# A change to a kernel

A Trainium2 kernel in Tile. Each change is traced through the code before it is run; then its result is given, and at the end why.

## The inputs

From the reference program:

~~~python
D_MODEL = 2048
BATCH = 1
SEQ = 256
DEPTH = 2
CHUNK = 64
Q_BLOCK = 128
NORM_EPS = 1e-6
A_HEADS = 8
A_HEAD_DIM = 128
IDX_HEADS = 16
IDX_DIM = 64
TOPK_MAX = 256
POOL_WINDOWS = (2, 4, 8, 16)
POOL_GROUP = 256
POOL_WIDTH = POOL_GROUP * len(POOL_WINDOWS)
C_HEADS = 8
Q_LORA = 512
KV_LORA = 256
QK_NOPE = 128
QK_ROPE = 64
V_HEAD = 128
ROPE_THETA = 10000.0
LRU_WIDTH = 1024
LRU_BLOCKS = 8
LRU_CONV = 4
LRU_C = 8.0
D_FF = 4096
FFN_CONV = 3
A_WIDTH = A_HEADS * A_HEAD_DIM
AB_IN = 3 * A_WIDTH + IDX_HEADS * IDX_DIM + IDX_DIM + IDX_HEADS + POOL_WIDTH
AB_OUT = A_WIDTH + POOL_WIDTH
CD_IN = Q_LORA + KV_LORA + QK_ROPE + 2 * LRU_WIDTH
CD_OUT = C_HEADS * V_HEAD + LRU_WIDTH
N_EVEN = (DEPTH + 1) // 2
N_ODD = DEPTH // 2
kernel_name = 'hybrid_dsa_pool_mla_rglru_convffn'
~~~

The reference program's inputs, by name, type and shape:

~~~text
x: float32 [1, 256, 2048]
positions: int32 [1, 256]
mix_pre_g: float32 [2, 2048]
mix_post_g: float32 [2, 2048]
ffn_pre_g: float32 [2, 2048]
ffn_post_g: float32 [2, 2048]
ffn_up: float32 [2, 2048, 8192]
ffn_conv_w: float32 [2, 3, 8192]
ffn_conv_b: float32 [2, 8192]
ffn_down: float32 [2, 4096, 2048]
ab_w_in: float32 [1, 2048, 5200]
pool_w: float32 [1, 4, 256, 256]
pool_b: float32 [1, 4, 256]
pool_scale: float32 [1, 1024]
ab_w_out: float32 [1, 2048, 2048]
cd_w_in: float32 [1, 2048, 2880]
q_norm_g: float32 [1, 512]
w_q_up: float32 [1, 512, 1536]
kv_norm_g: float32 [1, 256]
w_kv_up: float32 [1, 256, 2048]
lru_conv_w: float32 [1, 4, 1024]
lru_conv_b: float32 [1, 1024]
lru_wa: float32 [1, 8, 128, 128]
lru_ba: float32 [1, 1024]
lru_wx: float32 [1, 8, 128, 128]
lru_bx: float32 [1, 1024]
lru_lambda: float32 [1, 1024]
cd_w_out: float32 [1, 2048, 2048]
~~~

## The kernel

This version passes the check below. Parts that the changes do not touch are left out, as marked.

~~~python
import math
from contextlib import ExitStack
import concourse.bass as bass
import concourse.tile as tile
from concourse import mybir
from concourse.masks import make_identity
from concourse._compat import with_exitstack
F32 = mybir.dt.float32
F32R = mybir.dt.float32r
I32 = mybir.dt.int32
AF = mybir.ActivationFunctionType
ALU = mybir.AluOpType
AX = mybir.AxisListType
P = 128
T = 256
D = 2048
KD = D // P
DFF = 4096
EPS = 1e-6
NEG = -1e30
RAWS = 4
PIECES = 5
HP = 400
LP = 500
KEEP_WARM = 4
WARM = 8
HOLD = 3
ROOT = 15
EARLY = 6
SINGLE = 2
LRU_EARLY = 4
AHEAD = 4
BEF = 3
_VECS = [
# ... lines 35 to 39 left out
_COL = {}
# ... lines 41 to 46 left out
NPK = _n + 17
@with_exitstack
def trunk(ctx: ExitStack, tc: tile.TileContext, a: dict, out: bass.AP):
    nc = tc.nc
    cpool = ctx.enter_context(tc.tile_pool(name="cpool", bufs=1))
    hpool = ctx.enter_context(tc.tile_pool(name="hpool", bufs=1))
    wpool = ctx.enter_context(tc.tile_pool(name="wpool", bufs=RAWS))
    spool = ctx.enter_context(tc.tile_pool(name="spool", bufs=1))
    psum = ctx.enter_context(tc.tile_pool(name="psum", bufs=8, space=bass.MemoryType.PSUM))
    cnt = [0]
    def nm(s):
        cnt[0] += 1
        return f"{s}_{cnt[0]}"
    def w1(shape=None, dt=F32):
        return spool.tile(shape or [P, T], dt, tag="w1", name=nm("w1"), bufs=5)
    def w2(shape):
        return spool.tile(shape, F32, tag="w2", name=nm("w2"), bufs=7)
    def acc_bank(shape):
        return psum.tile(shape, F32, tag="ps", name=nm("acc"))
    def ms_bank(shape):
        return psum.tile(shape, F32, tag="ps", name=nm("ms"))
    xT = cpool.tile([P, KD, T], F32, tag="xT", name="xT")
    pk = cpool.tile([P, NPK], F32, tag="pk", name="pk")
    ident = cpool.tile([P, P], F32, tag="ident", name="ident")
    ones = cpool.tile([P, P], F32, tag="ones", name="ones")
    nc.gpsimd.memset(ones, 1.0)
    one1 = cpool.tile([1, 2], F32, tag="one1", name="one1")
    nc.gpsimd.memset(one1, 1.0)
    eps_c = cpool.tile([P, 3], F32, tag="eps", name="eps_c")
# ... lines 76 to 78 left out
    def load_table(after=None):
        def go():
            nc.scalar.activation(eps_c[:, 1:2], eps_c[:, 0:1], AF.Abs_reciprocal_sqrt)
        if after is None:
            go()
        else:
            with tc.issue_after(after.ins):
                go()
    def col(name, vec, i):
        c0, w = _COL[name]
        return pk[:, c0 + vec * w + i:c0 + vec * w + i + 1]
    jobs = []
    state = {"piece": 0, "take": 0, "count": 0, "seq": 0, "hold": 0, "after": (), "stop": 1 << 30}
    def plan(tag, src, cw, ks, n, single=0):
        k0 = 0
        while k0 < ks:
            m = min(n, ks - k0) if k0 >= single else 1
            jobs.append({"tag": tag, "src": src, "k0": k0, "n": m, "cw": cw, "raw": None})
            k0 += m
    def plan2(tag0, src0, tag1, src1, cw, ks, n, single=0):
        i = len(jobs)
        plan(tag0, src0, cw, ks, n, single)
        plan(tag1, src1, cw, ks, n, single)
        m = (len(jobs) - i) // 2
        jobs[i:] = [jobs[i + x % 2 * m + x // 2] for x in range(2 * m)]
    def load_x(k0, k1):
        nc.sync.dma_start(xT[:, k0:k1, :], a["xT"][:, k0:k1, :])
    def emit_dma(j):
        if j["raw"] is None:
            if "x" in j:
                load_x(*j["x"])
            t = wpool.tile([P, j["n"], j["cw"]], F32, tag="wr", name=nm("wr"), bufs=RAWS)
            src = j["src"][j["k0"] * P:(j["k0"] + j["n"]) * P, :]
            nc.sync.dma_start(t, src.rearrange("(k p) c -> p k c", p=P))
            j["raw"] = t
    def emit_piece(j):
        emit_dma(j)
        hi = wpool.tile([P, j["n"], j["cw"]], F32R, tag="wh", name=nm("wh"), bufs=PIECES)
        lo = wpool.tile([P, j["n"], j["cw"]], F32R, tag="wl", name=nm("wl"), bufs=PIECES)
        with ExitStack() as es:
            if state["hold"]:
                for i in state["after"]:
                    es.enter_context(tc.issue_after(i.ins))
                state["hold"] -= 1
            state["act"] = nc.scalar.copy(hi, j["raw"])
            state["dve"] = nc.vector.tensor_tensor(lo, j["raw"], hi.bitcast(F32), op=ALU.subtract)
        j["hi"], j["lo"] = hi, lo
    def behind_pieces(fn):
        with tc.issue_after(state["act"].ins), tc.issue_after(state["dve"].ins):
            return fn()
    def ahead(upto):
        while state["piece"] < min(upto, len(jobs), state["stop"]):
            emit_piece(jobs[state["piece"]])
            state["piece"] += 1
        for j in jobs[state["piece"]:state["piece"] + RAWS - 1]:
            emit_dma(j)
    def take(tag):
        i = state["take"]
        state["take"] += 1
        ahead(i + PIECES - 1)
        j = jobs[i]
        assert j["tag"] == tag, (j["tag"], tag)
        return j["hi"], j["lo"], j["k0"], j["n"]
    queue = []
    def later(pieces, fn):
        state["seq"] += 1
        queue.append((state["count"] + pieces, state["seq"], fn))
    def between(mm):
        state["count"] += 1
        while True:
            due = sorted(q for q in queue if q[0] <= state["count"])
            if not due:
                return
            queue.remove(due[0])
            with tc.issue_after(mm.ins):
                due[0][2]()
    def flush():
        while queue:
            q = min(queue)
            queue.remove(q)
            q[2]()
    F4 = [P] * 4
    WIDE = [(0,), (1,), (2,), (3,)]
    def three(ps, wh, wl, x, k, start, stop):
        nc.tensor.matmul(ps, wh, x.hi(k), start=start, stop=False, skip_group_check=True)
        nc.tensor.matmul(ps, wl, x.hi(k), start=False, stop=False, skip_group_check=True)
        return nc.tensor.matmul(ps, wh, x.lo(k), start=False, stop=stop, skip_group_check=True)
    def product(banks, layout, widths, pieces, x, ks, korder, before_last=None):
        nb = len(layout)
        last = pieces[-1][2] + pieces[-1][3] == ks
        tiles = [(hi, lo, kk, k0 + kk) for hi, lo, k0, n in pieces for kk in range(n)]
        if last:
            groups = [[(t, b) for t in tiles] for b in range(nb)]
        else:
            groups = [[(t, b) for t in tiles for b in range(nb)]]
        for group in groups:
            apart = [(*t, b, slice(P * layout[b][0], P * layout[b][0] + P)) for t, b in group if type(layout[b]) is tuple]
            for hi, lo, kk, i, b, c in apart:
                mm = nc.tensor.matmul(banks[b], hi[:, kk, c], x.both(korder[i] if korder else i), start=i == 0, stop=False,
                                      skip_group_check=True)
            for hi, lo, kk, i, b, c in apart:
                mm = nc.tensor.matmul(banks[b][:, 0, :], lo[:, kk, c], x.hi(korder[i] if korder else i), start=False,
                                      stop=i == ks - 1, skip_group_check=True)
            for (hi, lo, kk, i), b in group:
                if type(layout[b]) is tuple:
                    continue
                if last and before_last is not None and b == nb - 1 and i == tiles[-2][3]:
                    before_last(banks)
                k = korder[i] if korder else i
                for j, m in enumerate(layout[b]):
                    c = slice(P * m, P * m + widths[m])
                    mm = three(banks[b][:widths[m], j, :], hi[:, kk, c], lo[:, kk, c], x, k,
                               i == 0 and j == 0, i == ks - 1 and j == len(layout[b]) - 1)
        for _ in pieces:
            between(mm)
    def chunk(tag, x, ks, widths, korder=None, layout=None, before_last=None):
        n = len(widths)
        if layout is None:
            layout = [list(range(i, min(i + 2, n))) for i in range(0, n, 2)]
        banks = [acc_bank([P, 2, T]) for _ in layout]
        done = 0
        while done < ks:
            pieces = [take(tag)]
            if before_last is not None and done + 2 * pieces[0][3] == ks:
                pieces.append(take(tag))
            product(banks, layout, widths, pieces, x, ks, korder, before_last)
            done += sum(x[3] for x in pieces)
        return banks
    def chunk2(tag0, tag1, x, ks):
        banks = [[make([P, 2, T]) for _ in range(2)] for make in (acc_bank, ms_bank)]
        done = 0
        while done < ks:
            for tag, bk in zip((tag0, tag1), banks):
                piece = take(tag)
                if done == 0:
                    hi, lo, _, n = piece
                    for w, xx in ((hi, x.hi), (lo, x.hi), (hi, x.lo)):
                        for m in range(4):
                            mm = nc.tensor.matmul(bk[m // 2][:, m % 2, :], w[:, 0, P * m:P * m + P], xx(0),
                                             start=w is hi and xx == x.hi and m % 2 == 0, stop=False, skip_group_check=True)
                    if n == 1:
                        between(mm)
                        continue
                    piece = (hi[:, 1:n, :], lo[:, 1:n, :], 1, n - 1)
                product(bk, [[0, 1], [2, 3]], F4, [piece], x, ks, None)
            done = piece[2] + piece[3]
        return banks
    def merge(dst, bank):
        t = w1()
        nc.scalar.copy(t, bank[:, 1, :])
        nc.vector.tensor_tensor(dst, bank[:, 0, :], t, op=ALU.add)
    def tok_chunk(tag, x, ks, cw):
        banks = [acc_bank([P, cw]) for _ in range(2)]
        done = 0
        while done < ks:
            hi, lo, k0, n = take(tag)
            last = done + n == ks
            if last:
                order = [(k, b) for b in range(2) for k in range(n)]
            else:
                order = [(k, b) for k in range(n) for b in range(2)]
            for kk, b in order:
                k = k0 + kk
                xhk, xlk = x.hi(k)[:, b * P:(b + 1) * P], x.lo(k)[:, b * P:(b + 1) * P]
                nc.tensor.matmul(banks[b], xhk, hi[:, kk, :], start=done + kk == 0, stop=False)
                nc.tensor.matmul(banks[b], xhk, lo[:, kk, :], start=False, stop=False)
                mm = nc.tensor.matmul(banks[b], xlk, hi[:, kk, :], start=False, stop=done + kk == ks - 1)
            done += n
            between(mm)
        return banks
    def H(i, dt=F32):
        return hpool.tile([P, 8, T], dt, tag=f"H{i}", name=nm(f"H{i}"))
    def big(idx, dt=F32):
        return [H(i, dt) for i in idx]
    class Halves:
        def __init__(self, idx):
            self.t = [hpool.tile([P, 4, 2, T], F32R, tag=f"H{i}", name=nm(f"H{i}")) for i in idx]
        def hi(self, k):
            return self.t[k // 4][:, k % 4, 0, :]
        def lo(self, k):
            return self.t[k // 4][:, k % 4, 1, :]
        def both(self, k):
            return self.t[k // 4][:, k % 4, :, :]
        def __add__(self, other):
            r = Halves(())
            r.t = self.t + other.t
            return r
    def at(b):
        def f(k, n=None):
            t = b[k // 8]
            return t[:, k % 8, :] if n is None else t[:, k % 8:k % 8 + n, :]
        return f
    def split(src, hi, lo):
        i = nc.scalar.copy(hi, src)
        nc.vector.tensor_tensor(lo, src, hi.bitcast(F32), op=ALU.subtract)
        return i
    def bc(r, n=2):
        return r[:, None, :].to_broadcast([P, n, T])
    def root(ps, n, tag, with_table=None, with_step=None):
        r = spool.tile([P, T], F32, tag=f"r_{tag}", name=nm("rstd"))
        t = w1()
        i = nc.scalar.activation(r, ps, AF.Abs_reciprocal_sqrt, bias=eps_c[:, 0:1], scale=1.0 / n)
        early = with_table(r, i) if with_table else None
        nc.vector.scalar_tensor_tensor(t, r, -0.5 / n, r, op0=ALU.mult, op1=ALU.mult)
        nc.vector.scalar_tensor_tensor(t, ps, n * EPS, t, op0=ALU.add, op1=ALU.mult)
        if with_step:
            with_step(t, early)
        nc.vector.scalar_tensor_tensor(r, t, 1.5, r, op0=ALU.add, op1=ALU.mult)
        return r
    def rstd_from(parts, n, tag):
        ps = ms_bank([P, T])
        for i, s in enumerate(parts):
            nc.tensor.matmul(ps, ones, s, start=i == 0, stop=i == len(parts) - 1)
        return root(ps, n, tag)
    def columns(r, scale=1.0):
        c = spool.tile([P, 2], F32, tag="rcol", name=nm("rcol"), bufs=2)
        ps = ms_bank([P, 2])
        for i in range(2):
            nc.tensor.matmul(ps[:, i:i + 1], r[0:1, i * P:(i + 1) * P], one1[:, 0:1], start=True, stop=True)
        nc.vector.tensor_scalar(c, ps, scale, None, op0=ALU.mult)
        return c
    def x_squares():
        s = spool.tile([P, 2, T], F32, tag="s_pre", name=nm("sq"))
        for k in range(0, KD, 2):
            if k == 0:
                nc.scalar.activation(s, xT[:, 0:2, :], AF.Square)
            else:
                t = w2([P, 2, T])
                nc.scalar.activation(t, xT[:, k:k + 2, :], AF.Square)
                nc.vector.tensor_tensor(s, s, t, op=ALU.add)
        return [s[:, 0, :], s[:, 1, :]]
    def pre(gname, layer, k, x):
        g = col(gname, layer, k)
        i = nc.scalar.activation(x.hi(k), xT[:, k, :], AF.Copy, scale=g)
        return i, nc.vector.scalar_tensor_tensor(x.lo(k), xT[:, k, :], g, x.hi(k).bitcast(F32), op0=ALU.mult, op1=ALU.subtract)
    def squares(parts, k0, st):
        for i, ps in enumerate(parts):
            k = k0 + i
            t = st["s"] if k == 0 else w1()
            sq = nc.scalar.activation(t, ps, AF.Square)
            if k >= KD - 2:
                st["tail"].append(t)
            elif k > 0:
                nc.vector.tensor_tensor(st["s"], st["s"], t, op=ALU.add)
        return sq
    def gained(parts, k0, gname, layer, mg):
        for i, ps in enumerate(parts):
            nc.scalar.activation(mg(k0 + i), ps, AF.Copy, scale=col(gname, layer, k0 + i))
    def residual(mg, st, gname, layer, x):
        wm = ms_bank([P, T])
        for _ in range(KEEP_WARM):
            nc.tensor.matmul(wm, ones, st["tail"][-1], start=True, stop=True)
        first = st["first"]
        def table(r, act):
            u, d = w1(), w1()
            nc.vector.tensor_tensor(u, first[:, 0, :], r, op=ALU.mult)
            nc.vector.tensor_tensor(x.hi(0), u, first[:, 1, :], op=ALU.add)
            nc.gpsimd.tensor_tensor(d, first[:, 1, :], x.hi(0).bitcast(F32), op=ALU.subtract)
            with tc.issue_after(act.ins):
                st["rest"]()
            return u, d
        def low(t, ud):
            u, d = ud
            nc.vector.scalar_tensor_tensor(u, t, 1.5, u, op0=ALU.add, op1=ALU.mult)
            st["low"] = nc.vector.tensor_tensor(x.lo(0), d, u, op=ALU.add)
        rs = root(st["ps"], D, "post", table, low)
        def step(k, n):
            xs = xT[:, k:k + n, :]
            t = w2([P, n, T])
            nc.vector.tensor_tensor(t, mg(k, n), bc(rs, n), op=ALU.mult)
            nc.vector.tensor_tensor(xs, xs, t, op=ALU.add)
            for i in range(max(k, 1), k + n):
                did = pre(gname, layer, i, x)
                if i == 1:
                    state.update(after=did, hold=HOLD, stop=1 << 30)
# ... lines 354 to 363 left out
    def last_sum(pref, layer, o, ks, gname, u, gb):
# ... lines 365 to 373 left out
        ss = spool.tile([P, 2, 4], F32, tag="sm", name="ss", bufs=4)
        pre_b = spool.tile([P, 2], F32, tag="rcol", name=nm("pre"), bufs=2)
        pre_n = spool.tile([P, 2], F32, tag="rcol", name=nm("pre"), bufs=2)
        rs = spool.tile([P, 2], F32, tag="rcs", name="rs")
        tn = spool.tile([P, 2], F32, tag="lz", name="tn")
        def part(c):
            return slice(512 * c, 512 * c + 512)
        def take_out(c, b, bank):
            nc.scalar.activation(w2([P, 512]), bank, AF.Square, accum_out=ss[:, b, c:c + 1])
            nc.vector.tensor_tensor(u[b][:, part(c)], bank, gb[:, part(c)], op=ALU.mult)
# ... lines 384 to 391 left out
        banks = [acc_bank([P, 512]) for _ in range(2)]
        def products(b, tiles):
            for hi, lo, kk, k in tiles:
                xh, xl = o.hi(k)[:, b * P:(b + 1) * P], o.lo(k)[:, b * P:(b + 1) * P]
                nc.tensor.matmul(banks[b], xh, hi[:, kk, :], start=k == 0, stop=False)
                nc.tensor.matmul(banks[b], xh, lo[:, kk, :], start=False, stop=False)
                mm = nc.tensor.matmul(banks[b], xl, hi[:, kk, :], start=False, stop=k == ks - 1)
            return mm
        def last_root(b):
            r, t, s = rs[:, b:b + 1], tn[:, b:b + 1], ss[:, b, 3:4]
            nc.scalar.activation(r, s, AF.Abs_reciprocal_sqrt, bias=pre_b[:, b:b + 1], scale=1.0 / D)
            nc.vector.scalar_tensor_tensor(t, r, -0.5 / D, r, op0=ALU.mult, op1=ALU.mult)
            nc.vector.scalar_tensor_tensor(t, s, pre_n[:, b:b + 1], t, op0=ALU.add, op1=ALU.mult)
            nc.vector.scalar_tensor_tensor(r, t, 1.5, r, op0=ALU.add, op1=ALU.mult)
        def scaled(b, c):
            v = u[b][:, part(c)]
            if c % 2:
                nc.scalar.activation(v, v, AF.Copy, scale=rs[:, b:b + 1])
            else:
                nc.vector.tensor_scalar(v, v, rs[:, b:b + 1], None, op0=ALU.mult)
        def back(b, c):
            pt = ms_bank([P, 4, P])
            for j in range(4):
                nc.tensor.transpose(pt[:, j, :], u[b][:, 512 * c + P * j:512 * c + P * j + P], ident)
            xs = xT[:, 4 * c:4 * c + 4, b * P:(b + 1) * P]
            nc.vector.tensor_tensor(xs, xs, pt, op=ALU.add)
            nc.sync.dma_start(out[:, 4 * c:4 * c + 4, b * P:(b + 1) * P], xs)
        done = 0
        while done < ks - AHEAD:
            hi, lo, k0, n = take(f"{pref}3")
            for kk in range(n):
                for b in range(2):
                    mm = products(b, [(hi, lo, kk, k0 + kk)])
            done += n
            between(mm)
        tiles = []
        while done < ks:
# ... lines 429 to 449 left out
    def head(score_mm, qscale, bias, v_of, oh_, ol_, gap=2, end=None):
        def scores():
            ps = ms_bank([P, 3 * P])
            score_mm(ps)
            s = w2([P, 3 * P])
            mx = spool.tile([P, 8], F32, tag="sm", name=nm("sm"), bufs=4)
            for i, sl in enumerate((S0, S1)):
                nc.vector.scalar_tensor_tensor(s[:, sl], ps[:, sl], qscale[:, i:i + 1], bias[:, sl], op0=ALU.mult, op1=ALU.add)
                nc.vector.tensor_reduce(mx[:, i:i + 1], s[:, sl], op=ALU.max, axis=AX.X, negate=True)
            for i, sl in enumerate((S0, S1)):
                nc.scalar.activation(s[:, sl], s[:, sl], AF.Exp, bias=mx[:, i:i + 1], accum_out=mx[:, 2 + i:3 + i])
            nc.vector.reciprocal(mx[:, 4:6], mx[:, 2:4])
            for i, sl in enumerate((S0, S1)):
                nc.scalar.activation(s[:, sl], s[:, sl], AF.Copy, scale=mx[:, 4 + i:5 + i])
            later(gap, lambda: transposes(s))
        def transposes(s):
            pt = ms_bank([P, 3 * P])
            for i in range(3):
                nc.tensor.transpose(pt[:, i * P:(i + 1) * P], s[:, i * P:(i + 1) * P], ident)
            pT = w2([P, 3 * P])
            nc.scalar.copy(pT, pt)
            later(2, lambda: values(pT))
        def values(pT):
            o = ms_bank([P, T])
            nc.tensor.matmul(o, v_of(0), pT[:, 0:T], start=True, stop=False, skip_group_check=True)
            nc.tensor.matmul(o[:, P:T], v_of(1), pT[:, T:], start=False, stop=True, skip_group_check=True)
            i = split(o, oh_, ol_)
            if end is not None:
                end(i)
        return scores
    ab, cd = a["ab_w_in"], a["cd_w_in"]
    AB_Q, AB_K, AB_V, AB_QI, AB_KI, AB_U = 0, 1024, 2048, 3072, 4096, 4176
# ... lines 482 to 486 left out
        def __init__(self, ap, order):
            self.ap, self.order = ap, order
        def __getitem__(self, key):
            k0 = self.order[key[0].start // P] * P
            return self.ap[k0:k0 + key[0].stop - key[0].start, :]
    for c in range(4):
        plan(f"abo{c}", a["ab_w_out"][:, 512 * c:512 * c + 512], 512, 16, 2)
    def plan_ffn(layer):
        up = a["ffn_up"][layer]
        for c in range(8):
            g, v = up[:, 512 * c:512 * c + 512], up[:, DFF + 512 * c:DFF + 512 * c + 512]
            if c == 0:
                plan2(f"g{layer}{c}", g, f"v{layer}{c}", v, 512, 16, 2)
            else:
                plan(f"g{layer}{c}", g, 512, 16, 2)
                plan(f"v{layer}{c}", v, 512, 16, 2)
        for c in range(4):
            plan(f"d{layer}{c}", a["ffn_down"][layer][:, 512 * c:512 * c + 512], 512, 32, 2)
    plan_ffn(0)
    plan2("xl0", cd[:, 832:1344], "xl1", cd[:, 1344:1856], 512, 16, 2)
    plan("cq", cd[:, 0:512], 512, 16, 2)
    plan("ckv", cd[:, 512:832], 320, 16, 2)
    for i in range(2):
        plan(f"qu{i}", a["w_q_up"][:, 768 * i:768 * i + 768], 768, 4, 1)
        for g in (2 * i, 2 * i + 1):
            plan(f"kv{g}", a["w_kv_up"][:, 512 * g:512 * g + 512], 512, 2, 2)
        plan(f"yg{i}", cd[:, 1856 + 512 * i:2368 + 512 * i], 512, 16, 2)
    CD_ORDER = [0, 1, 2, 3, 8, 9, 10, 11, 4, 5, 6, 7, 12, 13, 14, 15]
    for c in range(4):
        plan(f"cdo{c}", _Rows(a["cd_w_out"][:, 512 * c:512 * c + 512], CD_ORDER), 512, 16, 2)
    plan_ffn(1)
    emit_dma(jobs[0])
    nc.scalar.dma_start(pk[:, 0:KD], a["pk"][:, 0:KD])
    nc.scalar.dma_start(xT[:, 0:1, :], a["xT"][:, 0:1, :])
    load_table()
    emit_dma(jobs[1])
    load_x(1, 2)
    for k in range(2, KD, 2):
        jobs[k + 1]["x"] = (k, k + 2)
    for i in range(2, RAWS + 1):
        emit_dma(jobs[i])
    later(8, lambda: nc.sync.dma_start(pk[:, KD:], a["pk"][:, KD:]))
    wm = ms_bank([P, P])
    for _ in range(WARM):
        nc.tensor.matmul(wm, ones, ones, start=True, stop=True)
    make_identity(nc, ident)
    xg = Halves((0, 1, 2, 3))
    def first_pre(k):
        for i in (k, k + 1):
            pre("mix_pre_g", 0, i, xg)
    pre("mix_pre_g", 0, 0, xg)
    ahead(2)
    pre("mix_pre_g", 0, 1, xg)
    ahead(4)
    first_pre(2)
    for k in range(4, KD, 2):
        later(k - 3, lambda k=k: first_pre(k))
    R = {}
    def squared():
        R["sq"] = x_squares()
    def rooted():
        R["rp"] = rstd_from(R.pop("sq") if "sq" in R else x_squares(), D, "pre")
    def raw_evac(banks, dst, k):
        for b, bank in enumerate(banks):
            nc.scalar.copy(dst[:, k + 2 * b:k + 2 * b + 2, :], bank)
    qi = H(6)
    later(12, lambda: behind_pieces(squared))
    first, second = chunk2("qi0", "qi1", xg, 16)
    raw_evac(first + second, qi, 0)
    bki, = chunk("ki", xg, 16, [80])
    ki2 = spool.tile([P, T], F32, tag="krz0", name="ki2")
    wT = spool.tile([P, 2, 16], F32, tag="wT", name="wT")
    def keys():
        rooted()
        rp = R["rp"]
        nc.vector.tensor_tensor(ki2[0:64, :], bki[0:64, 0, :], rp[0:64, :], op=ALU.mult)
        nc.vector.tensor_tensor(ki2[64:P, :], bki[0:64, 0, :], rp[0:64, :], op=ALU.mult)
        wi = w1([16, T])
        nc.vector.tensor_tensor(wi, bki[64:80, 0, :], rp[64:80, :], op=ALU.mult)
        def weights():
            R["rcol"] = columns(rp)
            wps = ms_bank([P, 2, 16])
            for i in range(2):
                nc.tensor.transpose(wps[:, i, :], wi[:, i * P:(i + 1) * P], ident[0:16, 0:16])
            for i in range(2):
                nc.vector.tensor_scalar(wT[:, i, :], wps[:, i, :], R["rcol"][:, i:i + 1], 2.0 ** -5, op0=ALU.mult, op1=ALU.mult)
        later(2, weights)
    later(1, keys)
    score = spool.tile([P, 3 * P], F32, tag="score", name="score")
    def index_pair(h):
        banks = [ms_bank([P, 3 * P]) for _ in range(2)]
        for sl, qs, ks in ((S0, S0, S0), (S1, slice(P, T), slice(0, T))):
            for j, lg in enumerate(banks):
                pr = slice(64 * j, 64 * j + 64)
                nc.tensor.matmul(lg[:, sl], qi[pr, h // 2, qs], ki2[pr, ks], start=True, stop=True)
        for j, lg in enumerate(banks):
            rl = w2([P, 3 * P])
            nc.scalar.activation(rl, lg, AF.Relu)
            for i, sl in enumerate((S0, S1)):
                w = wT[:, i, h + j:h + j + 1]
                if h + j == 0:
                    nc.vector.tensor_scalar(score[:, sl], rl[:, sl], w, None, op0=ALU.mult)
                else:
                    nc.vector.scalar_tensor_tensor(score[:, sl], rl[:, sl], w, score[:, sl], op0=ALU.mult, op1=ALU.add)
    def select():
        nc.gpsimd.memset(score[0:64, 64:128], -3.0e38)
        nc.gpsimd.memset(score[0:64, P + 192:P + 256], -3.0e38)
        for sl in (S0, S1):
            for r in range(8):
                m8 = spool.tile([P, 8], F32, tag="m8", name=nm("m8"), bufs=2)
                nc.vector.max(m8, score[:, sl])
                nc.vector.match_replace(out=score[:, sl], in_to_replace=m8, in_values=score[:, sl], imm_value=-3.4e38)
        nc.vector.tensor_scalar(score, score, -3.39e38, NEG, op0=ALU.is_gt, op1=ALU.mult)
# ... lines 600 to 604 left out
    for i in range(2):
        for b, bank in enumerate(tok_chunk(f"ab{AB_V + 512 * i}", xg, 16, 512)):
            nc.scalar.activation(vv[:, b, 512 * i:512 * i + 512], bank, AF.Copy, scale=R["rcol"][:, b:b + 1])
    rcs = spool.tile([P, 2], F32, tag="rcs", name="rcs")
    nc.vector.tensor_scalar(rcs, R["rcol"], 128 ** -0.5, None, op0=ALU.mult)
    rp = R["rp"]
    q, kk_ = H(4), H(5)
    ao = Halves((8, 9, 10, 11))
    def dsa_scores(h):
        def f(ps):
            nc.tensor.matmul(ps[:, S0], q[:, h, 0:P], kk_[:, h, 0:P], start=True, stop=True)
            nc.tensor.matmul(ps[:, S1], q[:, h, P:T], kk_[:, h, :], start=True, stop=True)
        return f
    def dsa_head(h, end=None):
        return head(dsa_scores(h), rcs, score, lambda b: vv[:, b, P * h:P * h + P], ao.hi(h), ao.lo(h), end=end)
    for i in range(2):
        for m, bank in enumerate(chunk(f"ab{AB_Q + 512 * i}", xg, 16, F4, layout=WIDE)):
            merge(q[:, 4 * i + m, :], bank)
        for m, bank in enumerate(chunk(f"ab{AB_K + 512 * i}", xg, 16, F4, layout=WIDE)):
            merge(kk_[:, 4 * i + m, :], bank)
            if m % 2:
                kp = kk_[:, 4 * i + m - 1:4 * i + m + 1, :]
                nc.vector.tensor_tensor(kp, kp, bc(rp), op=ALU.mult)
        for h in range(4 * i, 4 * i + 4):
            later(2 + 3 * (h % 4), dsa_head(h, load_table if h == 7 else None))
    pw = H(6)
    nc.gpsimd.dma_start(pw, a["pool_w"].rearrange("(k p) d -> p k d", p=P))
    rc0 = _COL["rcount"][0]
    PAD = 16
    def pool_group(g, banks):
# ... lines 635 to 637 left out
        for j in range(2):
            merge(u[:, j, PAD:], banks[j])
        nc.vector.tensor_tensor(u[:, :, PAD:], u[:, :, PAD:], bc(rp), op=ALU.mult)
        s, lo_ = u, 0
        for j in range(g + 1):
# ... lines 643 to 651 left out
        nc.vector.tensor_tensor(pl[:, :, 0:win - 1], pl[:, :, 0:win - 1], u[:, :, PAD:PAD + win - 1], op=ALU.subtract)
        def product():
            for m in range(2):
                o = ms_bank([P, T])
                for k in range(2):
                    nc.tensor.matmul(o, pw[:, 2 * g + k, m * P:(m + 1) * P], pl[:, k, :], start=k == 0, stop=k == 1)
                bt = w1()
                t = 2 * g + m
                nc.vector.tensor_scalar(bt, o, col("pool_b", 0, t), col("pool_scale", 0, t), op0=ALU.add, op1=ALU.mult)
                split(bt, ao.hi(8 + t), ao.lo(8 + t))
        later(3 + g % 2, product)
    for i in range(2):
        banks = chunk(f"ab{AB_U + 512 * i}", xg, 16, F4, layout=WIDE)
        for b in range(2):
            pool_group(2 * i + b, banks[2 * b:2 * b + 2])
    def out_proj(pref, layer, o, ks, gname, mg, then, korder=None):
        st = {"s": spool.tile([P, T], F32, tag="s_post", name=nm("sq")), "tail": []}
        for c in range(3):
            banks = chunk(f"{pref}{c}", o, ks, F4, korder, WIDE)
            parts = [mg(4 * c + m) for m in range(4)]
            for m in range(4):
                merge(parts[m], banks[m])
            squares(parts, 4 * c, st)
            gained(parts, 4 * c, gname, layer, mg)
        if then is not None:
            st["first"] = spool.tile([P, 2, T], F32, tag="s_pre", name=nm("first"))
            for i, src in enumerate((mg(0), xT[:, 0, :])):
                nc.scalar.activation(st["first"][:, i, :], src, AF.Copy, scale=col(*then, 0))
        st["ps"] = ms_bank([P, T])
        def early(banks):
            for m in range(2):
                merge(mg(12 + m), banks[m])
            squares(parts[:2], 12, st)
            nc.tensor.matmul(st["ps"], ones, st["s"], start=True, stop=False)
        state["stop"] = state["take"] + ks // 2 + BEF
        parts = [mg(12), mg(13)]
        banks = chunk(f"{pref}3", o, ks, F4, korder, [(0,), (1,), [2], [3]], early)
        parts += [banks[2][:, 0, :], banks[3][:, 0, :]]
        sq = squares(parts[2:], 14, st)
        for i, t in enumerate(st["tail"]):
            nc.tensor.matmul(st["ps"], ones, t, start=False, stop=i == 1)
        with tc.issue_after(sq.ins):
            gained(parts[:2], 12, gname, layer, mg)
        st["rest"] = lambda: gained(parts[2:], 14, gname, layer, mg)
        return st
    mg = at(big((0, 1)))
    st = out_proj("abo", 0, ao, 16, "mix_post_g", mg, ("ffn_pre_g", 0))
    flush()
    def ffn(layer, mg, st, xgi, hi_, mgi):
        xg = Halves(xgi)
        residual(mg, st, "ffn_pre_g", layer, xg)
        hid = Halves(hi_)
        last = []
        def conv(banks, c, b, half):
            u = w2([P, 2, 2 + T])
            t = w2([P, 2, T])
            nc.gpsimd.memset(u[:, :, 0:2], 0.0)
            if len(banks) == 4:
                for j in range(2):
                    merge(u[:, j, 2:], banks[2 * b + j])
                nc.vector.tensor_tensor(u[:, :, 2:], u[:, :, 2:], bc(R["rp"]), op=ALU.mult)
            else:
                nc.vector.tensor_tensor(u[:, :, 2:], banks[b], bc(R["rp"]), op=ALU.mult)
            for j in range(2):
                i = 32 * half + 4 * c + 2 * b + j
                cw = [col("ffn_conv_w", 3 * layer + x, i) for x in range(3)]
                nc.scalar.activation(t[:, j, :], u[:, j, 2:], AF.Identity, scale=cw[2], bias=col("ffn_conv_b", layer, i))
                nc.vector.scalar_tensor_tensor(t[:, j, :], u[:, j, 1:1 + T], cw[1], t[:, j, :], op0=ALU.mult, op1=ALU.add)
                nc.vector.scalar_tensor_tensor(t[:, j, :], u[:, j, 0:T], cw[0], t[:, j, :], op0=ALU.mult, op1=ALU.add)
            return t
        for c in range(8):
            if c == 0:
                later(ROOT, rooted)
                gb, vb = chunk2(f"g{layer}{c}", f"v{layer}{c}", xg, 16)
            else:
                gb = chunk(f"g{layer}{c}", xg, 16, F4, layout=WIDE)
            gates = []
            for b in range(2):
                t = conv(gb, c, b, 0)
                nc.scalar.activation(t, t, AF.Gelu_apprx_tanh)
                gates.append(t)
            if c:
                vb = chunk(f"v{layer}{c}", xg, 16, F4, layout=WIDE)
            for b in range(2):
                t = conv(vb, c, b, 1)
# ... lines 737 to 745 left out
        mg2 = at(big(mgi))
        st2 = out_proj(f"d{layer}", layer, hid, 32, "ffn_post_g", mg2, ("mix_pre_g", 1) if layer == 0 else None)
        return mg2, st2
    cs = spool.tile([P, 2, T], F32, tag="cs", name="cs")
    cosb, sinb = cs[:, 0, :], cs[:, 1, :]
    lam = spool.tile([P, 8], F32, tag="lam", name="lam")
    lz = spool.tile([P, 8], F32, tag="lz", name="lz")
    lw = spool.tile([P, 8], F32, tag="lw", name="lw")
    def tables():
# ... lines 755 to 775 left out
        MAGIC = 1.5 * 2.0 ** 23
# ... lines 777 to 786 left out
            nc.vector.tensor_scalar(kf, ang, 1.0 / per, None, op0=ALU.mult)
            nc.vector.tensor_scalar(kf, kf, MAGIC, None, op0=ALU.add)
            nc.vector.tensor_scalar(kf, kf, MAGIC, None, op0=ALU.subtract)
            for c in (c1, c2, c3):
                nc.vector.scalar_tensor_tensor(ang, kf, -c, ang, op0=ALU.mult, op1=ALU.add)
        reduce_by(2048.0)
        reduce_by(1.0)
        PI_IN = 3.1415925
        nc.vector.tensor_scalar(ang, ang, PI_IN, -PI_IN, op0=ALU.min, op1=ALU.max)
        nc.scalar.activation(sinb, ang, AF.Sin)
        nc.vector.scalar_tensor_tensor(ang, ang, -1.0, ang, op0=ALU.mult, op1=ALU.max)
        nc.vector.tensor_scalar(ang, ang, -1.0, math.pi / 2, op0=ALU.mult, op1=ALU.add)
        load_table(nc.scalar.activation(cosb, ang, AF.Sin))
    mg, st = ffn(0, mg, st, (2, 3, 4, 5), (6, 7, 8, 9, 10, 11, 0, 1), (2, 3))
    xg = Halves((4, 5, 6, 10))
    residual(mg, st, "mix_pre_g", 1, xg)
    gw = H(9)
    gwv = gw.rearrange("p k t -> p (k t)").rearrange("p (x n d) -> p x n d", x=2, n=8)
    nc.gpsimd.dma_start(gwv[:, 0], a["lru_wa"].rearrange("(n p) d -> p n d", p=P))
    nc.gpsimd.dma_start(gwv[:, 1], a["lru_wx"].rearrange("(n p) d -> p n d", p=P))
    hl = H(11)
    def lru_conv(bank, k):
        u = w2([P, 2, 3 + T])
        nc.gpsimd.memset(u[:, :, 0:3], 0.0)
        nc.vector.tensor_tensor(u[:, :, 3:], bank, bc(R["rp"]), op=ALU.mult)
        for j in range(2):
            i = k + j
            cw = [col("lru_conv_w", x, i) for x in range(4)]
            xc = hl[:, i, :]
            nc.scalar.activation(xc, u[:, j, 3:], AF.Identity, scale=cw[3], bias=col("lru_conv_b", 0, i))
            for x in (2, 1, 0):
                nc.vector.scalar_tensor_tensor(xc, u[:, j, x:x + T], cw[x], xc, op0=ALU.mult, op1=ALU.add)
    gth, gin = H(2), H(3)
    def lru_gates(k):
        for x, (bias, dst) in enumerate((("lru_ba", gth), ("lru_bx", gin))):
            gp = ms_bank([P, 2, T])
            for j in range(2):
                nc.tensor.matmul(gp[:, j, :], gwv[:, x, k + j, :], hl[:, k + j, :], start=True, stop=True)
            for j in range(2):
                nc.scalar.activation(dst[:, k + j, :], gp[:, j, :], AF.Sigmoid, bias=col(bias, 0, k + j))
        for j in range(2):
            nc.scalar.activation(gth[:, k + j, :], gth[:, k + j, :], AF.Tanh, scale=lam[:, k + j:k + j + 1])
    def low(fn, k):
        with tc.high_priority(offset=-LP):
            fn(k)
    def lru_pair(k):
        xc, th, gi = (t[:, k:k + 2, :] for t in (hl, gth, gin))
        t = w2([P, 2, T])
        nc.scalar.activation(t, th, AF.Abs_reciprocal_sqrt, scale=-1.0, bias=1.0)
        nc.scalar.activation(t, t, AF.Square)
        nc.vector.tensor_tensor(xc, xc, gi, op=ALU.mult)
        nc.vector.scalar_tensor_tensor(gi, th, -1.0, t, op0=ALU.add, op1=ALU.mult)
        nc.vector.scalar_tensor_tensor(t, gi, 2.0, t, op0=ALU.add, op1=ALU.mult)
        nc.vector.tensor_tensor(xc, xc, t, op=ALU.mult)
        nc.vector.scalar_tensor_tensor(gi, th, 1.0, t, op0=ALU.add, op1=ALU.mult)
        nc.scalar.activation(t, th, AF.Abs_reciprocal_sqrt, scale=-2.0 ** 96, bias=tiny_c)
        nc.vector.tensor_tensor(th, th, t, op=ALU.mult)
        nc.vector.scalar_tensor_tensor(t, th, 2.0 ** 95, t, op0=ALU.mult, op1=ALU.mult)
        nc.vector.scalar_tensor_tensor(t, t, 1.5, th, op0=ALU.add, op1=ALU.mult)
        nc.vector.scalar_tensor_tensor(xc, t, -2.0 ** 49, xc, op0=ALU.mult, op1=ALU.mult)
        for j in range(2):
            nc.vector.tensor_tensor_scan(hl[:, k + j, :], gi[:, j, :], xc[:, j, :], 0.0, op0=ALU.mult, op1=ALU.add)
    later(ROOT, rooted)
    first, second = chunk2("xl0", "xl1", xg, 16)
    rp = R["rp"]
    for k in range(0, 8, 2):
        lru_conv((first + second)[k // 2], k)
    for k in range(0, 8, 2):
        later((3, 4, 7, 8)[k // 2], lambda k=k: lru_gates(k))
        if k < LRU_EARLY:
            later((6, 8, 11, 14)[k // 2], lambda k=k: low(lru_pair, k))
    cbias = spool.tile([P, 3 * P], F32, tag="score", name="cbias")
    nc.gpsimd.memset(cbias, 0.0)
    nc.gpsimd.memset(cbias[0:64, 64:128], NEG)
    nc.gpsimd.memset(cbias[0:64, P + 192:P + 256], NEG)
    cq = Halves((0,))
    ckv = Halves((1,))
    def latent(banks, n, gname, c, size, rtag):
        s = spool.tile([P, T], F32, tag="s_post", name=nm("sq"))
        for b in range(n // 2):
            t = w2([P, 2, T])
            nc.vector.tensor_tensor(t, banks[b], bc(rp), op=ALU.mult)
            for j in range(2):
                k = 2 * b + j
                g = col(gname, 0, k)
                nc.scalar.activation(c.hi(k), t[:, j, :], AF.Copy, scale=g)
                nc.vector.scalar_tensor_tensor(c.lo(k), t[:, j, :], g, c.hi(k).bitcast(F32), op0=ALU.mult, op1=ALU.subtract)
                if k == 0:
                    nc.scalar.activation(s, t[:, j, :], AF.Square)
                else:
                    t2 = w1()
                    nc.scalar.activation(t2, t[:, j, :], AF.Square)
                    i = nc.vector.tensor_tensor(s, s, t2, op=ALU.add)
        R["latent"] = i
        def root():
            R[rtag] = rstd_from([s], size, rtag)
        return root
    bq = chunk("cq", xg, 16, F4)
    with tc.high_priority(offset=HP):
        later(4, latent(bq, 4, "q_norm_g", cq, 512, "post"))
    bkv = chunk("ckv", xg, 16, [P, P, 64])
    with tc.high_priority(offset=HP):
        later(2, latent(bkv, 2, "kv_norm_g", ckv, 256, "kv"))
    for k in range(LRU_EARLY, 8, 2):
        with tc.issue_after(R["latent"].ins):
            low(lru_pair, k)
    krz = [spool.tile([P, T], F32, tag=f"krz{i}", name=f"krz{i}") for i in range(2)]
    for i in range(2):
        nc.gpsimd.memset(krz[i], 0.0)
    kx = w2([32, 2, T])
    for i in range(2):
        sp = slice(32 * i, 32 * i + 32)
        nc.vector.tensor_tensor(kx[:, i, :], bkv[1][sp, 0, :], rp[sp, :], op=ALU.mult)
    kc, ks_ = w2([32, 2, T]), w2([32, 2, T])
    nc.vector.tensor_tensor(kc, kx, cosb[0:32, None, :].to_broadcast([32, 2, T]), op=ALU.mult)
    nc.vector.tensor_tensor(ks_, kx, sinb[0:32, None, :].to_broadcast([32, 2, T]), op=ALU.mult)
    for i in range(2):
        nc.gpsimd.tensor_tensor(krz[i][64 * i:64 * i + 32, :], kc[:, 0, :], ks_[:, 1, :], op=ALU.subtract)
        nc.gpsimd.tensor_tensor(krz[i][64 * i + 32:64 * i + 64, :], kc[:, 1, :], ks_[:, 0, :], op=ALU.add)
    qn, kn = H(7), H(8)
    v = H(9)
    qr = [spool.tile([P, T], F32, tag=f"qr{i}", name=f"qr{i}") for i in range(4)]
    vv = v.rearrange("p k t -> p (k t)").rearrange("p (b c) -> p b c", b=2)
    def query(g):
        banks = chunk(f"qu{g}", cq, 4, [P] * 6)
        raw_evac(banks[:2], qn, 4 * g)
        t1, t2 = w2([P, 2, T]), w2([P, 2, T])
        nc.vector.tensor_tensor(t1, banks[2], bc(cosb), op=ALU.mult)
        nc.vector.tensor_tensor(t2, banks[2], bc(sinb), op=ALU.mult)
        for h in range(4):
            sp = slice(32 * h, 32 * h + 32)
            dst = qr[2 * g + h // 2]
            d0 = 64 * (h % 2)
            eng = nc.vector if h < 2 else nc.gpsimd
            eng.tensor_tensor(dst[d0:d0 + 32, :], t1[sp, 0, :], t2[sp, 1, :], op=ALU.subtract)
            eng.tensor_tensor(dst[d0 + 32:d0 + 64, :], t1[sp, 1, :], t2[sp, 0, :], op=ALU.add)
    def key_value(g):
        hi, lo, _, _ = take(f"kv{g}")
        bk = ms_bank([P, 2, T])
        bv = ms_bank([P, 2, T])
        wh, wl = (w.rearrange("p k (h c) -> p k h c", h=2) for w in (hi, lo))
        for j in range(2):
            for k in range(2):
                three(bk[:, j, :], wh[:, k, j, 0:P], wl[:, k, j, 0:P], ckv, k, k == 0 and j == 0, k == 1 and j == 1)
        for b in range(2):
            for k in range(2):
                xhk, xlk = ckv.hi(k)[:, b * P:(b + 1) * P], ckv.lo(k)[:, b * P:(b + 1) * P]
                nc.tensor.matmul(bv[:, b, :], xhk, wh[:, k, :, P:], start=k == 0 and b == 0, stop=False, skip_group_check=True)
                nc.tensor.matmul(bv[:, b, :], xhk, wl[:, k, :, P:], start=False, stop=False, skip_group_check=True)
                mm = nc.tensor.matmul(bv[:, b, :], xlk, wh[:, k, :, P:], start=False, stop=k == 1 and b == 1, skip_group_check=True)
        between(mm)
        nc.vector.tensor_tensor(kn[:, 2 * g:2 * g + 2, :], bk, bc(R["kv"]), op=ALU.mult)
        for b in range(2):
            nc.scalar.activation(vv[:, b, T * g:T * g + T], bv[:, b, :], AF.Copy, scale=R["vcol"][:, b:b + 1])
    def value_columns():
        R["vcol"] = columns(R["kv"])
        R["qcol"] = columns(R["post"], 192 ** -0.5)
    oc = Halves((2, 3))
    def mla_scores(h):
        def f(ps):
            z, r = krz[h % 2], qr[h // 2]
            nc.tensor.matmul(ps[:, S0], qn[:, h, 0:P], kn[:, h, 0:P], start=True, stop=False)
            nc.tensor.matmul(ps[:, S0], r[:, 0:P], z[:, 0:P], start=False, stop=True)
            nc.tensor.matmul(ps[:, S1], qn[:, h, P:T], kn[:, h, :], start=True, stop=False)
            nc.tensor.matmul(ps[:, S1], r[:, P:T], z, start=False, stop=True)
        return f
    def mla_head(h):
        return head(mla_scores(h), R["qcol"], cbias, lambda b: vv[:, b, P * h:P * h + P], oc.hi(h), oc.lo(h))
    def gate_evac(banks, k0):
        for b, bank in enumerate(banks):
            k = k0 + 2 * b
            y = w2([P, 2, T])
            nc.vector.tensor_tensor(y, bank, bc(rp), op=ALU.mult)
            nc.scalar.activation(y, y, AF.Gelu_apprx_tanh)
            nc.vector.tensor_tensor(y, y, hl[:, k:k + 2, :], op=ALU.mult)
            t = od.t[k // 4][:, k % 4:k % 4 + 2, :, :]
            i = split(y, t[:, :, 0, :], t[:, :, 1, :])
        return i
    for g in range(2):
# ... lines 966 to 970 left out
        for h in range(4 * g, 4 * g + 4):
            later(1 + 2 * (h % 4), mla_head(h))
        yb = chunk(f"yg{g}", xg, 16, F4)
        if g == 0:
            yb0 = yb
# ... lines 976 to 982 left out
_WEIGHTS = {
# ... lines 984 to 988 left out
def _layout(inputs):
# ... lines 990 to 998 left out
    cols.append(np.tile(freq, 4).reshape(P, 1))
# ... lines 1000 to 1008 left out
def kernel(**inputs):
# ... lines 1010 to 1015 left out
    for n, arr in arrays.items():
        feed[f"in_{n}"] = arr
        args[n] = nc.dram_tensor(f"in_{n}", arr.shape, mybir.dt.from_np(arr.dtype), kind="ExternalInput").ap()
    o = nc.dram_tensor("out_x", (P, KD, T), F32, kind="ExternalOutput").ap()
# ... lines 1020 to 1024 left out
~~~

## The check

Each version is built for the chip and then run in the instruction-level simulator with its race detector on. The run must end, and the outputs must be finite and agree with the reference within bounds. A version can fail by a data race, a semaphore race, a deadlock, NaN or inf, wrong values, a read of memory that it has not written, or a refusal by the build. The simulator fills memory that was never written with NaN and refuses most reads of bytes that still belong to an earlier tile. Tile gives a tile its slot at its first write; tiles of one tag take their slots in the order in which the code first writes them, while other ready work may be reordered; a deadlock over slots is found when the kernel is built. The race detector takes semaphore waits and drains, with what follows from them, as order. Queue order serves between TensorE's matmuls and transposes, except in the row-tile case below; on another engine it does not order a compute instruction's write after an earlier compute instruction's read, whatever the distance. It also counts as data races, when nothing orders them, two engines on one PSUM bank and 32-partition quadrant, reads included; two matmuls from different row tiles of one tiling mode into one bank and quadrant; and two Pool instructions in which different Q7 cores both read or both write the same 16 partitions, the cores being counted from each operand's start partition. A wait on an engine's compute instruction covers its earlier compute instructions. Most reads of SBUF or PSUM bytes last written under another tensor's name are refused, padding included.

## Change 1, to the kernel above

~~~diff
--- before.py
+++ after.py
@@ -204,23 +204,25 @@
             product(banks, layout, widths, pieces, x, ks, korder, before_last)
             done += sum(x[3] for x in pieces)
         return banks
-    def chunk2(tag0, tag1, x, ks):
-        banks = [[make([P, 2, T]) for _ in range(2)] for make in (acc_bank, ms_bank)]
+    SEVEN = [WIDE, [(0,), (1,), [2, 3]]]
+    def chunk2(tag0, tag1, x, ks, layouts=SEVEN):
+        banks = [[acc_bank([P, 2, T]) for _ in lay] for lay in layouts]
         done = 0
         while done < ks:
-            for tag, bk in zip((tag0, tag1), banks):
+            for tag, lay, bk in zip((tag0, tag1), layouts, banks):
                 piece = take(tag)
                 if done == 0:
                     hi, lo, _, n = piece
+                    where = [(m, b, j, type(ms) is tuple) for b, ms in enumerate(lay) for j, m in enumerate(ms)]
                     for w, xx in ((hi, x.hi), (lo, x.hi), (hi, x.lo)):
-                        for m in range(4):
-                            mm = nc.tensor.matmul(bk[m // 2][:, m % 2, :], w[:, 0, P * m:P * m + P], xx(0),
-                                             start=w is hi and xx == x.hi and m % 2 == 0, stop=False, skip_group_check=True)
+                        for m, b, j, apart in where:
+                            mm = nc.tensor.matmul(bk[b][:, 1 if apart and xx == x.lo else j, :], w[:, 0, P * m:P * m + P], xx(0),
+                                                  start=w is hi and xx == x.hi and j == 0, stop=False, skip_group_check=True)
                     if n == 1:
                         between(mm)
                         continue
                     piece = (hi[:, 1:n, :], lo[:, 1:n, :], 1, n - 1)
-                product(bk, [[0, 1], [2, 3]], F4, [piece], x, ks, None)
+                product(bk, lay, F4, [piece], x, ks, None)
             done = piece[2] + piece[3]
         return banks
     def merge(dst, bank):
@@ -517,7 +519,7 @@
     plan_ffn(1)
     emit_dma(jobs[0])
     nc.scalar.dma_start(pk[:, 0:KD], a["pk"][:, 0:KD])
-    nc.scalar.dma_start(xT[:, 0:1, :], a["xT"][:, 0:1, :])
+    load_x(0, 1)
     load_table()
     emit_dma(jobs[1])
     load_x(1, 2)
@@ -552,7 +554,9 @@
     qi = H(6)
     later(12, lambda: behind_pieces(squared))
     first, second = chunk2("qi0", "qi1", xg, 16)
-    raw_evac(first + second, qi, 0)
+    for m, bank in enumerate(first + second[:2]):
+        merge(qi[:, m, :], bank)
+    raw_evac(second[2:], qi, 6)
     bki, = chunk("ki", xg, 16, [80])
     ki2 = spool.tile([P, T], F32, tag="krz0", name="ki2")
     wT = spool.tile([P, 2, 16], F32, tag="wT", name="wT")
@@ -706,12 +710,12 @@
             u = w2([P, 2, 2 + T])
             t = w2([P, 2, T])
             nc.gpsimd.memset(u[:, :, 0:2], 0.0)
-            if len(banks) == 4:
+            if 2 * b + 1 < len(banks):
                 for j in range(2):
                     merge(u[:, j, 2:], banks[2 * b + j])
                 nc.vector.tensor_tensor(u[:, :, 2:], u[:, :, 2:], bc(R["rp"]), op=ALU.mult)
             else:
-                nc.vector.tensor_tensor(u[:, :, 2:], banks[b], bc(R["rp"]), op=ALU.mult)
+                nc.vector.tensor_tensor(u[:, :, 2:], banks[2 * b], bc(R["rp"]), op=ALU.mult)
             for j in range(2):
                 i = 32 * half + 4 * c + 2 * b + j
                 cw = [col("ffn_conv_w", 3 * layer + x, i) for x in range(3)]
@@ -805,10 +809,15 @@
     nc.gpsimd.dma_start(gwv[:, 0], a["lru_wa"].rearrange("(n p) d -> p n d", p=P))
     nc.gpsimd.dma_start(gwv[:, 1], a["lru_wx"].rearrange("(n p) d -> p n d", p=P))
     hl = H(11)
-    def lru_conv(bank, k):
+    def lru_conv(banks, k):
         u = w2([P, 2, 3 + T])
         nc.gpsimd.memset(u[:, :, 0:3], 0.0)
-        nc.vector.tensor_tensor(u[:, :, 3:], bank, bc(R["rp"]), op=ALU.mult)
+        if len(banks) == 2:
+            for j in range(2):
+                merge(u[:, j, 3:], banks[j])
+            nc.vector.tensor_tensor(u[:, :, 3:], u[:, :, 3:], bc(R["rp"]), op=ALU.mult)
+        else:
+            nc.vector.tensor_tensor(u[:, :, 3:], banks[0], bc(R["rp"]), op=ALU.mult)
         for j in range(2):
             i = k + j
             cw = [col("lru_conv_w", x, i) for x in range(4)]
@@ -850,7 +859,7 @@
     first, second = chunk2("xl0", "xl1", xg, 16)
     rp = R["rp"]
     for k in range(0, 8, 2):
-        lru_conv((first + second)[k // 2], k)
+        lru_conv((first[0:2], first[2:4], second[0:2], second[2:])[k // 2], k)
     for k in range(0, 8, 2):
         later((3, 4, 7, 8)[k // 2], lambda k=k: lru_gates(k))
         if k < LRU_EARLY:
@@ -865,7 +874,12 @@
         s = spool.tile([P, T], F32, tag="s_post", name=nm("sq"))
         for b in range(n // 2):
             t = w2([P, 2, T])
-            nc.vector.tensor_tensor(t, banks[b], bc(rp), op=ALU.mult)
+            if len(banks) == n:
+                for j in range(2):
+                    merge(t[:, j, :], banks[2 * b + j])
+                nc.vector.tensor_tensor(t, t, bc(rp), op=ALU.mult)
+            else:
+                nc.vector.tensor_tensor(t, banks[b], bc(rp), op=ALU.mult)
             for j in range(2):
                 k = 2 * b + j
                 g = col(gname, 0, k)
@@ -881,7 +895,7 @@
         def root():
             R[rtag] = rstd_from([s], size, rtag)
         return root
-    bq = chunk("cq", xg, 16, F4)
+    bq = chunk("cq", xg, 16, F4, layout=WIDE)
     with tc.high_priority(offset=HP):
         later(4, latent(bq, 4, "q_norm_g", cq, 512, "post"))
     bkv = chunk("ckv", xg, 16, [P, P, 64])
~~~

### Trace

1. The hunks, in order.
- `chunk2`: layouts `SEVEN = [WIDE, [(0,), (1,), [2, 3]]]`, so 4 + 3 accumulator tiles of PSUM tag `ps` (bufs 8) where 2 + 2 stood. The first k-tile's loop gets a `where` list, and `product` gets `lay`.
- Start-up: the x tile 0 load moves from the scalar queue to the sync queue through `load_x(0, 1)`.
- `qi` evacuation: six `merge` calls plus `raw_evac(second[2:], qi, 6)`.
- `conv`: the test becomes `2 * b + 1 < len(banks)`, the other branch reads `banks[2 * b]`.
- `lru_conv`: takes a list of one or two banks, with merges into `u[:, j, 3:]`, and its caller slices the lists.
- `latent`: a merge branch under `len(banks) == n`.
- `cq` chunk: `layout=WIDE`, four banks where two stood.

2. `chunk2`, first k-tile. For `WIDE`, `where` is (0,0,0,True), (1,1,0,True), (2,2,0,True), (3,3,0,True). For the second layout it is (0,0,0,True), (1,1,0,True), (2,2,0,False), (3,2,1,False).
Pass (hi, x.hi) writes half 0 of each wide bank with start true. In the shared bank m=2 starts and m=3 writes half 1 without start.
Pass (lo, x.hi) adds to the same places. Pass (hi, x.lo) goes to `1 if apart and xx == x.lo else j`, so half 1 of a wide bank, start false.
Does that half hold stale sums? The Trainium skill's PSUM page says a `first_mm` matmul clears the written bits of the whole 2 KiB bank over the quadrants written, and a matmul without it overwrites where the bit is clear. Half 1 is therefore overwritten on its first write and accumulated afterwards.

3. `chunk2`, later trips. With n = 2 the rest piece is `(hi[:, 1:2, :], lo[:, 1:2, :], 1, 1)`. `product` uses i = 1, so `start=i == 0` is false. The wide banks get `x.both(1)`, 512 columns, exactly one bank, then lo into half 0.
The list layout [2, 3] goes through `three` into `banks[2][:128, j, :]`. On the last piece `last` is true and the groups run per bank. A group with an empty `apart` takes `mm` from `three`, the others from the lo loop, so `mm` is always bound. One `between` per piece remains, so `later(ROOT, rooted)` at 15 of 16 pieces still fires inside `chunk2`.

4. Banks. Is there a slot deadlock with seven held? During the `qi` call the queued work is `first_pre` and `squared`, neither of which takes PSUM. In the ffn and `xl` calls `rooted` takes one `ms_bank`, making eight of eight.
The warm bank, `st["ps"]` and the `out_proj` banks come earlier in the code. Their printed readers (`root`, `gained`) are ACT and DVE work that needs no later matmul. `residual` is partly left out. By the printed lines the holders drain without waiting on the new banks, and the following chunk's four banks wait only on merges. No cycle appears.

5. `load_x(0, 1)`. It writes the same bytes `xT[:, 0:1, :]`, and the first reader `pre("mix_pre_g", 0, 0, xg)` reads that tile by name, so Tile places the wait. Gain columns still arrive through the scalar queue's `pk` load. Only timing moves.

6. `qi`. `first + second[:2]` gives m = 0..5, each bank wide with both halves written. `second[2]` holds m = 2 and 3 of `qi1`, that is rows 6 and 7, and `raw_evac` with b = 0 copies to `dst[:, 6:8, :]`. All eight rows are covered. In `merge`, ACT reads half 1 and DVE reads half 0 plus an SBUF `t`: one PSUM input for DVE, as the skill requires. ACT and DVE share a bank, which Tile serialises.

7. `conv`. A four-bank list gives 1 < 4 and 3 < 4, so merges happen for both b. The three-bank `vb` gives b = 0: 1 < 3, merge banks 0 and 1; b = 1: 3 < 3 is false, and `banks[2]` is read whole, holding m = 2 and 3. The channel index `32 * half + 4 * c + 2 * b + j` agrees.

8. `lru_conv`. The slices are `first[0:2]`, `first[2:4]`, `second[0:2]` of length 2 and `second[2:]` of length 1. Lengths select the right branch, and `u[:, j, 3:]` is T wide. The queued `lru_gates` banks run beside four `cq` banks; the `xl` banks are read out by DVE and ACT work emitted before, so the tag still turns over.

9. `latent` for `cq`. `bq` has four wide banks and n = 4, so `len(banks) == n`. b = 0 merges banks 0 and 1, b = 1 merges 2 and 3. This is right.

10. `latent` for `ckv`. `bkv = chunk("ckv", xg, 16, [P, P, 64])` keeps the default layout: `range(0, 3, 2)` gives [[0, 1], [2]], so `bkv` has two banks. The call is `latent(bkv, 2, "kv_norm_g", ckv, 256, "kv")`, so n = 2.
Is the old branch taken? `len(banks) == n` is 2 == 2, true, so the merge branch runs although these banks are not wide.

11. Following that branch: `for b in range(1)`, j = 0 does `merge(t[:, 0, :], bkv[0])`. Bank 0 carries m = 0 in half 0 and m = 1 in half 1, so two different latent tiles are summed: a wrong value, finite.
Then j = 1 does `merge(t[:, 1, :], bkv[1])`. Its first instruction is `nc.scalar.copy(t, bank[:, 1, :])`, all 128 partitions of half 1.
Who wrote bank 1? The layout entry is [2] with `widths[2] = 64`, so every matmul goes to `banks[1][:64, 0, :]`. Half 1 is never written under this tile, and partitions 64 to 127 of half 0 are not either.

12. What do those bytes hold? The tag `ps` has eight slots, and by `ckv` all have been through wide chunks that wrote both halves of all partitions. The bytes of half 1 were last written under an earlier tile's name. `first_mm` clears bits, not data, so it does not claim them. The check refuses such a read. Were a slot's bytes fresh they would be NaN, also never written under this name.
The printed code has no memset and no other writer of `bkv[1]`; its other printed reader, `kx`, takes only `bkv[1][sp, 0, :]` at partitions 0 to 63.

13. The remaining place, high priority around `latent`: the extra `w1` tiles (bufs 5) are each released by the DVE add in `merge`, which needs no later tile. No slot cycle shows.

14. Weighing. Step 11's sum of two latent tiles would give wrong values, but only at the final comparison. The read of `bkv[1][:, 1, :]` is certain on every schedule and is met when the ACT copy executes. No build refusal or race was found before it. The forecast is a failure by a read of PSUM bytes that this tile never wrote and that still belong to an earlier one.

Verdict before the run: it reads memory that it has not written, or goes out of bounds (chance of passing: 3 in 100).

### Result

The version read memory that it had not written, or went out of bounds.

~~~text
RuntimeError: Attempt to read data for psum tensor acc_1641_9668 (id: 210) accessed memory that's potentially conflicting with
  - acc_1592_9374 (line 65, id: 197)
~~~

## Trying a fix

Steps 10 to 12 found it: acc_1641_9668 (id 210) is `bkv[1]`, its never-written half still belonging to acc_1592_9374 (id 197), `bq[0]`. `len(banks) == n` cannot tell layouts apart; a repair must state it, so `latent` gets a flag, set only for `cq`.

~~~diff
--- before.py
+++ after.py
@@ -871,9 +871,9 @@
     cq = Halves((0,))
     ckv = Halves((1,))
-    def latent(banks, n, gname, c, size, rtag):
+    def latent(banks, n, gname, c, size, rtag, wide=False):
         s = spool.tile([P, T], F32, tag="s_post", name=nm("sq"))
         for b in range(n // 2):
             t = w2([P, 2, T])
-            if len(banks) == n:
+            if wide:
                 for j in range(2):
                     merge(t[:, j, :], banks[2 * b + j])
@@ -898,5 +898,5 @@
     bq = chunk("cq", xg, 16, F4, layout=WIDE)
     with tc.high_priority(offset=HP):
-        later(4, latent(bq, 4, "q_norm_g", cq, 512, "post"))
+        later(4, latent(bq, 4, "q_norm_g", cq, 512, "post", wide=True))
     bkv = chunk("ckv", xg, 16, [P, P, 64])
     with tc.high_priority(offset=HP):
~~~

For `ckv` the loop runs once and reads `bkv[0]` whole, both halves written; `bkv[1]` is left to `kx`, which reads partitions 0 to 63 of half 0. The `cq` merges stay. Two `w1` tiles fewer are taken and no bank is added. The other length tests, in `conv` and `lru_conv`, match their layouts. The remaining risk is a race or a value error past the point where the run stopped; none shows in the printed lines. Chance of passing: 90 in 100.

The patched version passed the check.

The pass confirms that the flag cures the fault: `ckv` again reads `bkv[0]` whole, which ends the unwritten read and the mixed sum of step 11 together; the patched version was not run on a chip. It adds no ordering and gives up nothing of the change: `cq` keeps its four wide banks and merges. No other printed place needs mending. The words "a repair must state it" above are too strict: passing `bkv[:1]` to `latent` would also make `len(banks) == n` false for `ckv` (not run).

## Why change 1 failed

A reader such as an ACT copy or a DVE multiply may touch only bytes that were last written under its own tile's name, which here means by that tile's matmuls: the Trainium skill's PSUM page says `first_mm` clears bits, not data, and the check refuses most reads of bytes last written under another tensor's name. Before the change `latent` read each bank that it used with one multiply and never touched `bkv[1]`. A chip would be harmed (not run): the code itself sums two different latent tiles.

The trace in hindsight. The forecast was right. Step 10 decided it by evaluating `len(banks) == n` for the `ckv` call, and steps 11 and 12 followed it to the unwritten half.

Step 4 is false in "the queued work is `first_pre` and `squared`": the DMA `later(8, lambda: nc.sync.dma_start(pk[:, KD:], a["pk"][:, KD:]))` is queued too. It takes no PSUM, so the bank count stands. Its reader list also leaves out `squares` and `merge`, which read `out_proj` banks too. Its "the following chunk's four banks wait only on merges" is not exact: the chunk after `qi` is `ki` with one bank, and the shared bank [2, 3] is read directly, by `raw_evac` or by the multiply with `bc(R["rp"])`. Both the failing and the patched version built, so no slot deadlock came of it.

Step 3's "the others from the lo loop" misses the mixed group that the second layout of `SEVEN` forms before the last piece: its `mm` comes from `three`, so `mm` is bound there too. Step 4 rests partly on left-out `residual`. Step 12's claim that "all have been through wide chunks" was not traced slot by slot. The result settles it only for the slot that the message names.

To carry over. When a helper picks its data layout from a list's length, evaluate the test for every caller, including callers whose layout the change left alone, and ask which halves and partitions of each bank were written for that caller.
